# A change to a kernel

A Trainium2 kernel in raw Bass. Each change is traced through the code before it is run; then its result is given, and at the end why.

## The inputs

From the reference program:

~~~python
D_MODEL = 1024
BATCH = 1
SEQ = 512
DEPTH = 2
DEC_BATCH = 8
DEC_SEQ = 8
PAST_LEN = 2048
PAGE_SIZE = 128
N_A = DEPTH // 2
N_B = DEPTH - N_A
MEM_W = D_MODEL // 4
H_MEM = 4
MEM_HD = MEM_W // H_MEM
N_MEM = 256
RET_HD = 128
H_RET = (D_MODEL - MEM_W) // RET_HD
RET_W = H_RET * RET_HD
RET_CHUNK = 128
V_HD = 128
H_MLA = (D_MODEL - MEM_W) // V_HD
MLA_W = H_MLA * V_HD
Q_LORA = 384
KV_LORA = 256
NOPE = 128
ROPE = 64
Q_BLOCK = 128
D_FF = 4 * D_MODEL
ROPE_BASE = 10000.0
EPS = 1e-6
kernel_name = 'yoco_retention_mla_memory_decoder_step'
F32 = jnp.float32
~~~

The reference program's inputs, by name, type and shape:

~~~text
x_prompt: float32 [1, 512, 1024]
x_sample: float32 [8, 8, 1024]
mem_prompt: float32 [1, 256, 1024]
state_ret: float32 [1, 8, 6, 128, 128]
cache_mla: float32 [160, 128, 320]
cache_mem_k: float32 [2, 8, 256, 4, 64]
cache_mem_v: float32 [2, 8, 256, 4, 64]
page_table: int32 [8, 16]
a_norm1: float32 [1, 1024]
a_w_in: float32 [1, 1024, 3328]
a_w_out: float32 [1, 1024, 1024]
b_norm1: float32 [1, 1024]
b_w_in: float32 [1, 1024, 640]
b_q_norm: float32 [1, 384]
b_w_qb: float32 [1, 384, 1152]
b_w_out: float32 [1, 1024, 1024]
kv_norm: float32 [1024]
w_dkv: float32 [1024, 320]
kv_a_norm: float32 [256]
w_uk: float32 [6, 256, 128]
w_uv: float32 [6, 256, 128]
mem_norm: float32 [2, 1024]
w_mem_k: float32 [2, 1024, 256]
w_mem_v: float32 [2, 1024, 256]
mlp_norm: float32 [2, 1024]
w_up: float32 [2, 1024, 4096]
w_down: float32 [2, 4096, 1024]
final_norm: float32 [1024]
~~~

## The kernel

This version passes the check below. Parts that the changes do not touch are left out, as marked.

~~~python
from contextlib import ExitStack
import numpy as np
import concourse.bass as bass
from concourse import mybir
F32 = mybir.dt.float32
F32R = mybir.dt.float32r
I32 = mybir.dt.int32
ALU = mybir.AluOpType
ACT = mybir.ActivationFunctionType
AX = mybir.AxisListType.X
P = 128
D = 1024
KD = D // P
SEQ, NB, TS = 512, 8, 8
NS = NB * TS
ROWS = SEQ + NS
HALF = ROWS // 2
RT = SEQ // P
DEPTH = 2
H_MEM, MEM_HD, NMEM, MEM_W = 4, 64, 256, 256
H_RET, RET_W = 6, 768
H_MLA, Q_LORA, KV, NOPE, ROPE = 6, 384, 256, 128, 64
# ... lines 23 to 30 left out
DECAY = [float(1.0 - 2.0 ** (-5.0 - h)) for h in range(H_RET)]
TURNS = RT + 1 + H_MLA
MEM_UNITS = 2 * RT
UNITS = MEM_UNITS + RT * H_MLA
# ... lines 35 to 42 left out
CHUNK = 512
# ... lines 44 to 47 left out
M_OUT[0] = M_Z + 2 + 4 * H_RET
# ... lines 49 to 64 left out
A_XH = A_RES + ACTS
A_XL = A_XH + ACTS
A_MH = A_XL + ACTS
A_ML = A_MH + ACTS
# ... lines 69 to 71 left out
A_KT = A_WL + NSPLIT * KD * P * 4
A_MROW = A_KT + DEPTH * 2 * NMEM * 4
A_IDENT = A_MROW + DEPTH * 2 * 512 * 4
A_ONES = A_IDENT + 512
A_GAIN = A_ONES + 512
A_VEC = A_GAIN + 288
A_RSTD = A_VEC + 256
A_SS = A_RSTD + TILE
A_SQ = A_SS + TILE
A_T1 = A_SQ + TILE
A_T2 = A_T1 + TILE
# ... lines 83 to 88 stand in the diff
    def enter(self, i, lap):
        self.i, self.lap, self.at = i, lap, self.n
    def leave(self, laps):
        assert self.n - self.at == self.lap, (self.n - self.at, self.lap)
        self.n, self.i = self.at + laps * self.lap, None
    def value(self):
        return self.n if self.i is None else self.i * self.lap + self.n
def at(pos, i, lap=LAP):
# ... lines 97 to 99 left out
def build(nc, t, o):
    with ExitStack() as ctx:
# ... lines 102 to 105 left out
        def sem(name):
            return ctx.enter_context(nc.semaphore(name))
# ... lines 108 to 110 left out
        mh = sb("mh", [P, KD, ROWS], F32R, A_MH)
        ml = sb("ml", [P, KD, ROWS], F32R, A_ML)
# ... lines 113 to 115 left out
        kT = sb("kT", [P, DEPTH, 2, NMEM], F32, A_KT)
        mrow = sb("mrow", [P, DEPTH, 2, 2 * MEM_W], F32, A_MROW)
        ident = sb("ident", [P, P], F32, A_IDENT)
# ... lines 119 to 125 left out
        qm = sb("qm", [P, 2, ROWS], F32, A_QM)
# ... lines 127 to 141 left out
        maskA = takeA("maskA", [P, H_RET, P])
        maskS = takeA("maskS", [NS, H_RET, NS])
        qdec = takeA("qdec", [P, H_RET, P + NS])
        kdec = takeA("kdec", [P, 2 * H_RET])
# ... lines 146 to 182 left out
        for layer in range(DEPTH):
# ... lines 184 to 190 left out
            m["kc"] = tk(f"memkc{layer}", [P, 4, 2, MEM_W])
            m["vc"] = tk(f"memvc{layer}", [P, 4, 2, MEM_W])
# ... lines 193 to 197 left out
            m["OS"] = tk(f"memOS{layer}", [P, MEM_W])
# ... lines 199 to 206 left out
        CH = 8 * CKR * 4
# ... lines 208 to 210 left out
        mE = sb("mE", [P, 2, CHUNK], F32, A_XH + 2 * CH)
        mPT = sb("mPT", [P, 2, CHUNK], F32, A_RSTD)
# ... lines 213 to 221 left out
        ps = ctx.enter_context(nc.psum_tensor("ps", [P, 8, 512], F32))
# ... lines 223 to 245 left out
        ms_sc, ms_max, ms_exp, ms_ptr, ms_pt, ms_pv, ms_o, ms_otr, ms_hi, ms_lo = (
            sem(f"ms_{n}") for n in ("sc", "max", "exp", "ptr", "pt", "pv", "o", "otr", "hi", "lo"))
        s0_in = sem("s0_in")
        s_out = sem("s_out")
        r_rows, r_act, r_dve, r_kv, r_state, r_o = (
            sem(f"r_{n}") for n in ("rows", "act", "dve", "kv", "state", "o"))
        r_var, r_std, r_norm, r_back, r_mix, r_hi, r_lo = (
            sem(f"r_{n}") for n in ("var", "std", "norm", "back", "mix", "hi", "lo"))
        b_in, uk_in, uk_tr, uk_T = sem("b_in"), sem("uk_in"), sem("uk_tr"), sem("uk_T")
        c_done = sem("c_done")
        c_tr, c_row = sem("c_tr"), sem("c_row")
        qa_hi, qa_lo, qr_ready = sem("qa_hi"), sem("qa_lo"), sem("qr_ready")
        kv_ps, kv_act, kv_dve = sem("kv_ps"), sem("kv_act"), sem("kv_dve")
        ab_ps, l_q = sem("ab_ps"), sem("l_q")
        u_sc, u_max, u_exp, u_norm, u_tr, u_pt, u_pv, u_hi, u_lo = (
            sem(f"u_{n}") for n in ("sc", "max", "exp", "norm", "tr", "pt", "pv", "hi", "lo"))
        pg_in = [[sem(f"pg_in{n}_{bb}") for bb in range(2)] for n in range(5)]
        uv_in, uvs_in, table_in = sem("uv_in"), sem("uvs_in"), sem("table_in")
        l_tr, l_keys_act, l_keys_dve, l_new, l_probs, l_back, l_sc, l_max, l_exp, l_alpha, l_pv, l_o, l_fin = (
            sem(f"l_{n}") for n in ("tr", "keys_act", "keys_dve", "new", "probs", "back", "sc", "max", "exp", "alpha", "pv", "o", "fin"))
        uv_ps, uv_hi, uv_lo = sem("uv_ps"), sem("uv_hi"), sem("uv_lo")
        y_ready, y_rms, y_inv, y_tr, y_row_act, y_row_dve = sem("y_ready"), sem("y_rms"), sem("y_inv"), sem("y_tr"), sem("y_row_act"), sem("y_row_dve")
        left_ready, y_res, y_sq, y_ss, y_out_act = sem("left_ready"), sem("y_res"), sem("y_sq"), sem("y_ss"), sem("y_out_act")
        block = ctx.enter_context(nc.Block())
        n_out = [0]
        def chunk_step(n):
# ... lines 272 to 282 left out
            if 0 < n <= CHUNKS:
                t_order.append(("probs", n - 1, 0))
        t_order.append(("back", PAIRS - 1, 0))
        t_at = {what: x for x, what in enumerate(t_order)}
        def t_done(what):
            kind, n, u = what
# ... lines 289 to 296 stand in the diff
        def _(sp):
            def load(m, src, i=None, k=KD):
                if m >= NRAW or i is not None:
                    sp.wait_ge(wlo_ready, at(m - NRAW + 1, i))
                sp.dma_start(raw[:, m % NRAW, 0:k, :], src).then_inc(w_loaded[m % NRAW], 16)
            sp.dma_start(ident[:, :], t["c_ident"]).then_inc(mem_in, 16)
# ... lines 303 to 311 left out
            for h in range(H_RET):
# ... lines 313 to 357 left out
            for n in range(1, CHUNKS):
# ... lines 359 to 361 left out
                elif SLOT[n] == 4:
                    sp.wait_ge(out_dma, 16 * (2 * DEPTH + 2))
                    sp.wait_ge(u_sc, MEM_UNITS)
# ... lines 365 to 382 left out
        def _(pool):
# ... lines 384 to 416 left out
            for layer in range(DEPTH):
                for which, name in ((0, "mem_k"), (1, "mem_v")):
                    put(o[name][layer, 0].rearrange("(r p) h d -> p r (h d)", p=P),
                        mrow[:, layer, :, MEM_W * which:MEM_W * which + MEM_W])
            for h in range(H_RET):
# ... lines 422 to 429 left out
            pool.wait_ge(s_out, 32 * H_RET)
            pool.wait_ge(r_lo, H_RET)
# ... lines 432 to 443 left out
        def _(pe):
            mm = pe.matmul
            def dense(m, hi, lo, n=HALF, i=None, ready=None, k=None, part=None, half=None):
                k = k or k_tiles(m)
                part = part or range(k)
                if 0 in part and half != 1:
# ... lines 450 to 453 left out
                cols = ((0, 0),) if n != HALF else ((0, 0), (1, HALF)) if half is None else ((half, HALF * half),)
                for kk in part:
                    if ready is not None:
                        pe.wait_ge(ready[0], ready[1](kk))
                    for nth, (w, x) in enumerate(((wh, hi), (wh, lo), (wl, hi))):
                        for c, col in cols:
                            last = mm(ps[:, 2 * (m % 2) + c, 0:n], w[:, s, kk, :], x(kk, col, n),
                                      start=(kk == 0 and nth == 0), stop=(kk == k - 1 and nth == 2))
                if k - 1 in part:
                    last.then_inc(left_ready if half == 0 else acc_ready, 1)
# ... lines 464 to 492 left out
            mm(ps[:, 4, 0:NMEM], ones[:, :], ss[:, 0:NMEM], start=True, stop=True).then_inc(ss_ps, 1)
# ... lines 494 to 608 left out
            def ret_kv(h):
# ... lines 610 to 617 left out
                for half in range(2):
                    rows = slice(32 * half, 32 * half + 32)
                    mm(ps[rows, 7, 0:P], aTs[:, rows], vrs[:, :], start=True, stop=False)
                for b in range(NB // 2):
                    for half in range(2):
                        rows = slice(32 * half, 32 * half + 32)
                        last = mm(ps[rows, 7, 0:P], qexp[:, 4 * half + b, :], s0[:, 4 * half + b, :], start=False, stop=(b == NB // 2 - 1))
                last.then_inc(r_kv, 1)
            def ret_out(h):
                pe.wait_ge(r_state, h + 1)
                for n in range(RT):
                    last = mm(ps[:, 4, P * n:P * n + P], aT[:, n, :], vrow[:, n, :], start=True, stop=(n == 0))
                    if n:
                        last = mm(ps[:, 4, P * n:P * n + P], qd[:, P * n:P * n + P], st[:, n - 1, :], start=False, stop=True)
                last.then_inc(r_o, 1)
            def ret_back(h):
                pe.wait_ge(r_norm, h + 1)
                for n in range(RT):
                    pe.transpose(ps[:, 5, P * n:P * n + P], onorm[:, n, :], ident[:, :])
                pe.transpose(ps[:, 6, 0:NS], onorm[0:NS, RT, :], ident[0:NS, 0:NS]).then_inc(r_back, 1)
# ... lines 638 to 664 left out
            for h in range(1, H_RET):
                for part, (middle, end) in enumerate(((first_back if h == 1 else None, ret_rows), (None, ret_kv), (ret_out, None), (ret_back, None))):
                    z_tile(h, part, middle)
                    if (h, part) == (H_RET - 1, 3):
# ... lines 669 to 673 left out
            for k in range(2, 12):
                mem_step(0, k)
                if k in last_head:
                    last_head[k](H_RET - 1)
            def out_and_mlp(layer):
                if layer == 0:
                    pe.wait_ge(me_lo, RT)
                    pe.wait_ge(ms_lo, 2)
                    for part in (range(H_RET - 1), range(H_RET - 1, KD)):
                        for j in range(2):
                            dense(M_OUT[0] + j, tiles(mh), tiles(ml), ready=(r_lo, lambda kk: min(kk + 1, H_RET)), part=part)
                else:
                    pe.wait_ge(uv_lo, 1)
                    for j in range(2):
                        dense(M_OUT[1] + j, tiles(mh), tiles(ml), half=1)
                for j in range(2, KD):
                    dense(M_OUT[layer] + j, tiles(mh), tiles(ml))
                x0 = (8, 24)[layer]
                m0, h0 = M_MLP[layer], GROUP * NGROUP * layer
                def group(i, base):
# ... lines 694 to 700 left out
                    for j in range(KD - 1):
                        dense(m0 + base + GROUP + j, tiles(mh), tiles(ml), i=i, k=KD,
                              ready=(h_lo, lambda kk: at(h0 + base // 2 + kk + 1, i, GROUP)) if j == 0 else None)
                    for half in range(2):
                        dense(m0 + base + LAP - 1, tiles(mh), tiles(ml), i=i, k=KD, half=half)
# ... lines 706 to 716 left out
            for j in range(5):
                dense(M_BIN + j, tiles(mh), tiles(ml), ready=(mem_lo, lambda kk: 16 + kk + 1) if j == 0 else None)
# ... lines 719 to 748 left out
            def turn(n):
# ... lines 750 to 755 left out
                if n <= RT:
                    rows = P if n < RT else NS
                    for c in range(2):
                        pe.transpose(ps[0:rows, bank, P * c:P * c + P], cT[:, c, P * n:P * n + rows], ident[:, :])
                    pe.transpose(ps[0:rows, bank, 2 * P:2 * P + 64], krz[0:64, 0, P * n:P * n + rows], ident[0:64, 0:64]).then_inc(c_tr, 1)
                elif n < TURNS:
                    if n == RT + 1:
                        pe.wait_ge(uk_in, 32)
                    for c in range(2):
                        last = pe.transpose(ps[:, bank, P * c:P * c + P], uk[:, c, n - RT - 1, :], ident[:, :])
# ... lines 766 to 770 left out
            def key_or_value(e):
                if e >= 4:
                    pe.wait_ge((kv_act, kv_dve)[e % 2], (e - 4) // 2 + 1)
                for c in range(2):
                    if e < H_MLA:
                        last = mm(ps[:, e % 4, 0:SEQ], uk[:, c, e, :], cT[:, c, 0:SEQ], start=(c == 0), stop=(c == 1))
                    else:
                        r, half = (e - H_MLA) // 2, (e - H_MLA) % 2
                        last = mm(ps[:, e % 4, 0:3 * P], cT[:, c, P * r:P * r + P],
                                  uv[:, c, 3 * half:3 * half + 3, :].rearrange("p h v -> p (h v)"), start=(c == 0), stop=(c == 1))
# ... lines 781 to 783 left out
                    turn(k)
                key_or_value(k)
            pe.wait_ge(uk_T, H_MLA)
            for c in range(2):
                for h in range(H_MLA):
                    last = mm(ps[:, 6 + c, NS * h:NS * h + NS], ukT[:, h, P * c:P * c + P], qn[:, h, SEQ:ROWS], start=True, stop=True)
            last.then_inc(ab_ps, 1)
            pe.wait_ge(kv_act, ITEMS // 2)
            pe.wait_ge(kv_dve, ITEMS // 2)
            def unit_scores(q):
                if not 0 <= q < UNITS:
                    return
# ... lines 796 to 804 stand in the diff
                    keys = P * (i + 1)
                    mm(ps[:, q % 2, 0:keys], qn[:, h, P * i:P * i + P], kn[:, h, 0:keys], start=True, stop=False)
                    last = mm(ps[:, q % 2, 0:keys], qr[:, h // 2, P * i:P * i + P], krz[:, h % 2, 0:keys], start=False, stop=True)
                last.then_inc(u_sc, 1)
            def unit_turn(q):
                if not 0 <= q < UNITS:
                    return
                pe.wait_ge(u_norm, q + 1)
                if q:
# ... lines 814 to 822 stand in the diff
                last.then_inc(u_tr, 1)
            def unit_values(q):
# ... lines 825 to 839 stand in the diff
                        last = mm(ps[:, 3, 0:P], vrowB[:, j, P * h:P * h + P], mPT[:, q % 2, P * j:P * j + P], start=(j == 0), stop=(j == i))
                last.then_inc(u_pv, 1)
            def turned(kind, n, u=0):
                if (kind, n, u) not in t_at:
                    return
                x = t_at[kind, n, u]
# ... lines 846 to 848 left out
                if kind == "keys":
                    if u in (0, 2):
                        pe.wait_ge(pg_in[SLOT[n]][u // 2], 64 * SLOT[:n + 1].count(SLOT[n]))
                    for g in range(4):
                        bb, k, two = (4 * u + g) // 10, (4 * u + g) % 10 // 2, g % 2
                        rows = pages[SLOT[n]][bb][:, 2 * two:2 * two + 2, :].rearrange("p g n -> p (g n)")
                        last = pe.transpose(ps[:, bank, P * g:P * g + P], rows[:, P * k:P * k + P], ident[:, :])
                elif kind == "probs":
                    s = chunk_step(n)
                    pe.wait_ge(l_exp, s + 1)
                    for g in range(4):
                        last = pe.transpose(ps[:, bank, P * g:P * g + P], sE[:, s % 2, P * g:P * g + P], ident[:, :])
                elif kind == "new":
                    pe.wait_ge(l_exp, 5 * n + 1)
                    last = pe.transpose(ps[0:NEW, bank, 0:P], sE[:, n % 2, 0:NEW], ident[:, :])
                else:
                    pe.wait_ge(l_fin, n + 1)
                    for c in range(2):
                        last = pe.transpose(ps[:, bank, P * c:P * c + P], sO[:, P * c:P * c + P], ident[:, :])
                last.then_inc(l_tr, 1)
            def new_scores(n):
# ... lines 870 to 875 left out
                for c in range(3):
                    for bb in range(2):
                        kk = cT[:, c, SEQ:ROWS] if c < 2 else krz[:, 0, SEQ:ROWS]
                        last = mm(ps[64 * bb:64 * bb + HT, 6, 0:NEW], qs[:, c, 2 * pair + bb, :], kk, start=(c == 0), stop=(c == 2))
                last.then_inc(l_sc, 1)
            def page_scores(n):
# ... lines 882 to 888 left out
                for odd in range(2):
                    for c in range(3):
                        for bb in range(2):
                            x = 10 * bb + 2 * (2 * odd + c)
                            last = mm(ps[64 * bb:64 * bb + HT, 6, :].rearrange("p (g o k) -> p o g k", g=2, o=2)[:, odd],
# ... lines 894 to 896 left out
            def new_values(n):
# ... lines 898 to 903 left out
                for bb in range(2):
                    last = mm(ps[64 * bb:64 * bb + 64, 7, 0:KV], sPT[0:NEW, s % 2, 0, 64 * bb:64 * bb + 64], crow[0:NS, RT, 0:KV],
                              start=True, stop=True)
                last.then_inc(l_pv, 1)
            def page_values(n):
# ... lines 909 to 913 left out
                for g in range(4):
                    for bb in range(2):
                        last = mm(ps[64 * bb:64 * bb + 64, 7, 0:KV], sPT[:, s % 2, g, 64 * bb:64 * bb + 64], pages[SLOT[n]][bb][:, g, 0:KV],
                                  start=(g == 0), stop=(g == 3))
                last.then_inc(l_pv, 1)
            for n in range(-1, CHUNKS + 2):
                turned("keys", n, 0)
                page_scores(n - 1)
                turned("keys", n, 1)
                turned("keys", n, 2)
                page_values(n - 2)
                unit_values(2 * (n - 1))
                if n % 4 == 1:
                    turned("new", n // 4)
                unit_turn(2 * (n - 1) + 1)
                turned("keys", n, 3)
                unit_scores(2 * n + 1)
                new_scores(n)
                new_values(n - 1)
                turned("keys", n, 4)
                unit_scores(2 * (n + 1))
                if n % 4 == 2 and n > 2:
                    turned("back", n // 4 - 1)
# ... lines 937 to 943 stand in the diff
            dense(M_OUT[1] + 1, tiles(mh), tiles(ml), half=0)
            pe.wait_ge(uvs_in, 32)
            pe.wait_ge(l_back, PAIRS)
            pe.wait_ge(l_exp, 5 * PAIRS)
            for h in range(H_MLA):
                for c in range(2):
                    last = mm(ps[:, 6, NS * h:NS * h + NS], uvs[:, c, h, :], ols[:, c, h, :], start=(c == 0), stop=(c == 1))
            last.then_inc(uv_ps, 1)
            out_and_mlp(1)
            for first, stop in ((0, 2), (2, RT + 1)):
# ... lines 954 to 956 left out
                for r in range(first, stop):
                    rows = P if r < RT else NS
                    last = mm(ps[0:rows, 7, 64 * r:64 * r + 64], ss[:, P * r:P * r + rows], ones[:, 0:64], start=True, stop=True)
# ... lines 960 to 962 left out
                for n in range(2 * first, 2 * stop):
# ... lines 964 to 967 left out
                    for j in range(4):
                        last = pe.transpose(ps[0:rows, (n + 4) % 7, P * j:P * j + P], ytmp[:, 4 * g + j, P * r:P * r + rows], ident[:, :])
                    last.then_inc(y_tr, 1)
        @block.scalar
        def _(act):
            own = Count(act_own)
            def do(ins, count=own):
                ins.then_inc(count.sem, 1)
                count.n += 1
                act.wait_ge(count.sem, count.value())
            C = {s: Count(s) for s in (whi_ready, x_hi, sq_ready, h_hi, std_ready, mem_hi, kv_rows, gate_tanh, me_exp, me_pt,
                                       me_hi, ms_kT, ms_exp, ms_pt, ms_hi, r_act, r_std, r_hi, qa_hi,
                                       kv_act, u_exp, u_pt, u_hi, l_keys_act, l_new, l_exp, l_alpha, uv_hi, y_ready, y_rms, y_row_act, y_sq)}
            f = act.activation
            def w_head(m, i=None):
# ... lines 983 to 986 left out
                do(f(wh[:, m % 2, 0:k, :], raw[:, m % NRAW, 0:k, :], ACT.Copy), C[whi_ready])
# ... lines 988 to 997 left out
            def head(dst, src, g, count):
                do(f(dst, src, ACT.Copy, scale=gain[:, g:g + 1]), count)
# ... lines 1000 to 1003 left out
            for kk in range(KD):
                act.wait_ge(xT_taken, kk // 2 + 1)
                squares(memT[:, kk, :], NMEM)
                head(mh[:, kk, 0:NMEM], memT[:, kk, :], G_MEM + kk, C[mem_hi])
            w_head(0)
            root(1, D, rstd[:, 0:NMEM], NMEM)
            for kk in range(KD):
                head(mh[:, kk, NMEM:2 * NMEM], memT[:, kk, :], G_MEM + KD + kk, C[mem_hi])
# ... lines 1012 to 1017 left out
            for j in range(2):
                w_head(M_Z + j + 1)
                for m in range(4 * j, 4 * j + 4):
                    act.wait_ge(kv_rows_ps, m + 1)
                    col = MEM_W * (m % 4 // 2) + P * (m % 2)
                    do(f(mrow[:, m // 4, :, col:col + P], ps[:, 6 + m % 2, 0:2 * P].rearrange("p (r d) -> p r d", r=2), ACT.Copy), C[kv_rows])
            def mem_step(layer, k):
# ... lines 1025 to 1035 left out
                if 0 <= u < 2 * RT:
# ... lines 1037 to 1039 left out
                    do(f(mb["PT"][:, u % 2], ps[:, 2, :].rearrange("p (r c) -> p r c", r=2), ACT.Copy), C[me_pt])
                if k >= 4 and k % 2 == 0 and k < 2 * RT + 4:
                    i = (k - 4) // 2
                    act.wait_ge(me_pv, u0 + 2 * i + 2)
                    do(f(mh[:, 6:8, P * i:P * i + P], ps[:, 3, 0:2 * P].rearrange("p (b r) -> p b r", b=2), ACT.Copy), C[me_hi])
            def sample_keys(layer, b):
# ... lines 1046 to 1048 left out
                do(f(mem[layer]["kcT"][b % 4][:, :, :], ps[:, 4 + b % 2, :].rearrange("p (j m) -> p j m", j=2), ACT.Copy), C[ms_kT])
# ... lines 1050 to 1054 left out
            def sample_turn(layer, g):
                act.wait_ge(ms_ptr, 2 * layer + g + 1)
                do(f(mem[layer]["PTS"][:, :, :], ps[:, 7, 0:256].rearrange("p (r c) -> p r c", r=2), ACT.Copy), C[ms_pt])
            def sample_heads(layer, g):
                act.wait_ge(ms_otr, 2 * layer + g + 1)
                for a in range(2):
                    for j in range(2):
                        src = ps[64 * a:64 * a + 64, 7, P * j:P * j + P].rearrange("p (b h t) -> p b h t", b=4, h=H_MEM)[:, :, 2 * j + a, :]
                        dst = mh[64 * a:64 * a + 64, 6 + j, SEQ + 32 * g:SEQ + 32 * g + 32].rearrange("p (b t) -> p b t", b=4)
                        do(f(dst, src, ACT.Copy), C[ms_hi])
            def ret_rows(h):
                act.wait_ge(r_rows, h + 1)
                do(f(krow[:, :, :], ps[:, 4, :].rearrange("p (n d) -> p n d", n=RT), ACT.Copy, scale=kdec[:, h:h + 1]))
                do(f(vrow[:, :, :], ps[:, 5, :].rearrange("p (n d) -> p n d", n=RT), ACT.Copy), C[r_act])
# ... lines 1069 to 1073 left out
            def ret_back(h):
                act.wait_ge(r_mix, h + 1)
                do(f(mh[:, h, :], t1[:, :], ACT.Copy), C[r_hi])
# ... lines 1077 to 1104 left out
            for h in range(1, H_RET):
                for part, (middle, end) in enumerate(((first_back if h == 1 else None, ret_rows), (None, ret_kv), (ret_out, None), (ret_back, None))):
                    z_tile(h, part, middle)
                    if (h, part) == (H_RET - 1, 3):
# ... lines 1109 to 1113 left out
            for k in range(2, 12):
# ... lines 1115 to 1117 left out
                if k in last_head:
                    last_head[k](H_RET - 1)
            def out_and_mlp(layer, g_next):
# ... lines 1121 to 1129 left out
                def group(base, i=None):
                    last = i is None
                    for j in range(GROUP):
                        act.wait_ge(acc_free, at(m0 + base + j + 1, i))
                        do(f(t2[:, :], t1[:, :], ACT.Square))
                        do(f(mh[:, j, :], t2[:, :], ACT.Copy), C[h_hi])
                        w_head(m0 + base + j + 2, i)
                    for j in range(KD):
                        m = m0 + base + GROUP + j
                        if last and m == M_END - 1:
                            for c in range(2):
# ... lines 1141 to 1145 left out
                                do(f(ytmp[:, j, part], res[:, j, part], ACT.Copy, scale=gain[:, G_FIN + j:G_FIN + j + 1]), C[y_ready])
                        elif last:
# ... lines 1148 to 1151 left out
                            else:
                                do(f(ytmp[:, j, :], res[:, j, :], ACT.Copy, scale=gain[:, G_FIN + j:G_FIN + j + 1]), C[y_ready])
# ... lines 1154 to 1164 left out
            for m in range(M_KV, M_QB):
                if m > M_KV:
                    w_head(m + 1)
                for kk in range(3 * (m - M_KV), min(3 * (m - M_KV) + 3, KD)):
                    head(mh[:, kk, :], res[:, kk, :], G_B1 + kk, C[mem_hi])
# ... lines 1170 to 1212 left out
            for e in range(0, ITEMS, 2):
                act.wait_ge(kv_ps, e + 1)
                if e < H_MLA:
                    do(f(kn[:, e, :], ps[:, e % 4, 0:SEQ], ACT.Copy), C[kv_act])
                else:
                    r, half = (e - H_MLA) // 2, (e - H_MLA) % 2
                    do(f(vrowB[:, r, 3 * P * half:3 * P * half + 3 * P], ps[:, e % 4, 0:3 * P], ACT.Copy), C[kv_act])
            def unit_exp(q):
                if not 0 <= q < UNITS:
                    return
                act.wait_ge(u_max, q + 1)
                if q >= 2:
                    act.wait_ge(u_tr, q - 1)
                v = 16 * (q % 2)
                if q < MEM_UNITS:
                    for b in range(2):
                        do(f(mE[:, q % 2, 256 * b:256 * b + 256], ps[:, q % 2, 256 * b:256 * b + 256], ACT.Exp,
                             bias=vec[:, v + 4 + b:v + 5 + b], scale=MEM_SCALE, accum_out=vec[:, v + 8 + b:v + 9 + b]),
                           C[u_exp] if b else own)
                else:
                    keys = P * ((q - MEM_UNITS) // H_MLA + 1)
                    do(f(mE[:, q % 2, 0:keys], ps[:, q % 2, 0:keys], ACT.Exp, bias=vec[:, v + 4:v + 5], scale=MLA_SCALE,
                         accum_out=vec[:, v + 8:v + 9]), C[u_exp])
            def unit_turn(q):
                if not 0 <= q < UNITS:
                    return
                act.wait_ge(u_tr, q + 1)
                if q >= 2:
                    act.wait_ge(u_pv, q - 1)
# ... lines 1242 to 1256 stand in the diff
                x = t_at["keys", n, u]
                act.wait_ge(l_tr, x + 1)
                if n >= 2:
                    act.wait_ge(l_sc, chunk_step(n - 2) + 1)
                do(f(cTs[n % 2][:, 4 * u:4 * u + 4, :], ps[:, 4 + x % 2, :].rearrange("p (g k) -> p g k", g=4), ACT.Copy), C[l_keys_act])
            def new_probs(n):
# ... lines 1263 to 1268 left out
                do(f(sPT[0:NEW, s % 2, 0, :], ps[0:NEW, 4 + x % 2, 0:P], ACT.Copy), C[l_new])
# ... lines 1270 to 1298 left out
            unit_values(UNITS - 1)
# ... lines 1300 to 1303 left out
            do(f(mh[:, 0:H_MLA, SEQ:ROWS], ps[:, 6, 0:H_MLA * NS].rearrange("p (h r) -> p h r", h=H_MLA), ACT.Copy), C[uv_hi])
            out_and_mlp(1, None)
            for first, stop in ((0, 2), (2, RT + 1)):
# ... lines 1307 to 1312 left out
                for r in range(first, stop):
                    rows = P if r < RT else NS
                    act.wait_ge(y_tr, 2 * r + 2)
                    do(f(yrow[r][0:rows, 512:D], ps[0:rows, (2 * r + 5) % 7, :], ACT.Copy, scale=vec[0:rows, 56 + r:57 + r]), C[y_row_act])
# ... lines 1317 to 1319 left out
        def _(dve):
            own = Count(dve_own)
            def do(ins, count=own):
                ins.then_inc(count.sem, 1)
                count.n += 1
                dve.wait_ge(count.sem, count.value())
            C = {s: Count(s) for s in (wlo_ready, acc_free, xT_taken, sq_used, mem_lo, x_lo, h_lo,
                                       me_max, me_norm, me_lo, ms_q, ms_max, ms_o, ms_lo, r_dve, r_state, r_var, r_norm, r_mix, r_lo,
                                       c_done, c_row, qa_lo, qr_ready, uk_T, kv_dve, l_q, u_max, u_norm, u_lo,
                                       l_keys_dve, l_probs, l_back, l_max, l_o, l_fin, uv_lo, y_inv, y_row_dve, y_res, y_ss)}
            tt, stt, ts, copy = dve.tensor_tensor, dve.scalar_tensor_tensor, dve.tensor_scalar, dve.tensor_copy
            def w_tail(m, i=None):
                dve.wait_ge(whi_ready, at(m + 1, i))
                k = k_tiles(m)
                do(tt(wl[:, m % 2, 0:k, :], raw[:, m % NRAW, 0:k, :], wh[:, m % 2, 0:k, :].bitcast(F32), ALU.subtract), C[wlo_ready])
            def tail(dst, src, g, hi, count):
                do(stt(dst, src, gain[:, g:g + 1], hi.bitcast(F32), ALU.mult, ALU.subtract), count)
            def add_squares(first, n=ROWS):
                dve.wait_ge(sq_ready, C[sq_used].n + 1)
                if first is None:
                    do(tt(ss[:, 0:n], ss[:, 0:n], sq[:, 0:n], ALU.add), C[sq_used])
# ... lines 1341 to 1347 left out
            def scaled(m, out, r):
                dve.wait_ge(acc_ready, m + 1)
                do(tt(halves(out), acc(m), halves(r), ALU.mult), C[acc_free])
# ... lines 1351 to 1353 left out
            def memory_tail(layer, kk):
                dve.wait_ge(mem_hi, KD * layer + kk + 1)
                c = NMEM * layer
                tail(ml[:, kk, c:c + NMEM], memT[:, kk, :], G_MEM + 8 * layer + kk, mh[:, kk, c:c + NMEM], C[mem_lo])
# ... lines 1358 to 1370 left out
            for m in range(M_MEM, M_Z):
# ... lines 1372 to 1376 left out
                dst = kT[:, m // 4, m % 2, :] if m % 4 < 2 else vT[:, 2 * (m // 4) + m % 2, :]
                do(tt(dst, ps[:, 2 * (m % 2), 0:NMEM], rstd[:, 0:NMEM], ALU.mult), C[acc_free])
# ... lines 1379 to 1383 left out
            do(tt(ropeC[:, :], ropeC[:, :], rstd[:, :], ALU.mult))
            do(tt(ropeS[:, :], ropeS[:, :], rstd[:, :], ALU.mult))
            for j in range(2):
                w_tail(M_Z + j + 1)
                scaled(M_Z + j, qm[:, j, :], rstd[:, :])
            def mem_queries(layer):
                qb = mem[layer]["qblk"]
                for a in range(2):
                    for j in range(2):
                        h = 2 * j + a
                        do(copy(qb[64 * a:64 * a + 64, j, :, TS * h:TS * h + TS],
                                qm[64 * a:64 * a + 64, j, SEQ:ROWS].rearrange("p (b t) -> p b t", t=TS)),
                           C[ms_q] if a and j else own)
            def mem_step(layer, k):
# ... lines 1398 to 1403 left out
                if k >= 5 and k % 2 and k < 2 * RT + 4:
                    i = (k - 5) // 2
                    dve.wait_ge(me_hi, RT * layer + i + 1)
                    do(tt(ml[:, 6:8, P * i:P * i + P], ps[:, 3, 0:2 * P].rearrange("p (b r) -> p b r", b=2),
                          mh[:, 6:8, P * i:P * i + P].bitcast(F32), ALU.subtract), C[me_lo])
                u = k - 1
                if 0 <= u < 2 * RT:
# ... lines 1411 to 1414 left out
                    do(tt(E, E, vec[:, v + 12:v + 14].unsqueeze(2).to_broadcast([P, 2, NMEM]), ALU.mult), C[me_norm])
# ... lines 1416 to 1422 left out
            def sample_norm(layer, g):
                dve.wait_ge(ms_pv, 2 * layer + g + 1)
                do(ts(mem[layer]["OS"][:, :], ps[:, 7, 256:256 + MEM_W], vec[:, 35:36], None, ALU.mult), C[ms_o])
# ... lines 1426 to 1535 left out
            def out_and_mlp(layer, g_next):
# ... lines 1537 to 1546 left out
                def group(base, i=None):
                    last = i is None
                    for j in range(GROUP):
# ... lines 1550 to 1553 left out
                        do(tt(ml[:, j, :], t2[:, :], mh[:, j, :].bitcast(F32), ALU.subtract), C[h_lo])
                        w_tail(m + 2, i)
                    for j in range(KD):
                        m = m0 + base + GROUP + j
                        if last and m == M_END - 1:
                            for c in range(2):
                                dve.wait_ge(*((acc_ready, M_END) if c else (left_ready, 2 * NGROUP + 2)))
                                part = slice(HALF * c, HALF * c + HALF)
                                do(tt(res[:, j, part], res[:, j, part], ps[:, 2 * (m % 2) + c, 0:HALF], ALU.add), C[y_res])
                                dve.wait_ge(y_sq, c + 1)
                                do(tt(ss[:, part], ss[:, part], sq[:, part], ALU.add), C[y_ss])
# ... lines 1565 to 1582 left out
            def rotary(m, outs, r, signal):
                dve.wait_ge(acc_ready, m + 1)
                do(tt(halves(t1[:, :]), acc(m), halves(ropeCb[:, :]), ALU.mult))
                for a in range(4):
                    b = 32 * (a ^ 1)
                    do(tt(halves(t2[32 * a:32 * a + 32, :]), acc(m)[b:b + 32], halves(ropeSb[b:b + 32, :]), ALU.mult), C[acc_free] if a == 3 else own)
                do(tt(t1[:, :], t1[:, :], t2[:, :], ALU.add))
                for nth, (out, a, b) in enumerate(outs):
                    do(tt(out, t1[a:b, :], r[a:b, :], ALU.mult), signal if nth == len(outs) - 1 else own)
            dve.wait_ge(b_in, 16 * 4)
            for m in range(M_KV, M_QB):
                if m > M_KV:
                    w_tail(m + 1)
                for kk in range(3 * (m - M_KV), min(3 * (m - M_KV) + 3, KD)):
                    dve.wait_ge(mem_hi, 16 + kk + 1)
                    tail(ml[:, kk, :], res[:, kk, :], G_B1 + kk, mh[:, kk, :], C[mem_lo])
# ... lines 1599 to 1610 left out
                else:
                    scaled(m, qm[:, m - M_BIN - 3, :], rstd[:, :])
# ... lines 1613 to 1647 left out
            for k in range(ITEMS):
# ... lines 1649 to 1655 left out
                if k % 2:
# ... lines 1657 to 1659 left out
                    else:
                        r, half = (k - H_MLA) // 2, (k - H_MLA) % 2
                        do(copy(vrowB[:, r, 3 * P * half:3 * P * half + 3 * P], ps[:, k % 4, 0:3 * P]), C[kv_dve])
            do(dve.memset(qs[64:P, 2, :, :], 0.0))
            do(dve.memset(qs[0:64, 3, :, :], 0.0))
            def rope_queries(half, which):
                for a in range(2):
                    do(copy(qs[64 * half:64 * half + 64, which, :, :].rearrange("p b (j a t) -> p a j b t", a=2, t=TS)[:, a],
                            qr[64 * a:64 * a + 64, :, SEQ:ROWS].rearrange("p j (b t) -> p j b t", t=TS)))
            def latent_queries(half, which, c, count=own):
                rows, src = (slice(0, P), slice(0, P)) if half is None else (slice(64 * half[0], 64 * half[0] + 64), slice(64 * half[1], 64 * half[1] + 64))
# ... lines 1671 to 1681 left out
            def unit_max(q):
                if not 0 <= q < UNITS:
                    return
                v = 16 * (q % 2)
                dve.wait_ge(u_sc, q + 1)
                if q < MEM_UNITS:
                    do(dve.reduce_max(vec[:, v:v + 2], ps[:, q % 2, :].rearrange("p (b m) -> p b m", b=2), AX))
                    do(ts(vec[:, v + 4:v + 6], vec[:, v:v + 2], -MEM_SCALE, None, ALU.mult), C[u_max])
                else:
                    i = (q - MEM_UNITS) // H_MLA
                    last = ps[:, q % 2, P * i:P * i + P]
                    do(tt(last, last, diag[:, :], ALU.add))
                    do(dve.reduce_max(vec[:, v:v + 1], ps[:, q % 2, 0:P * (i + 1)], AX))
                    do(ts(vec[:, v + 4:v + 5], vec[:, v:v + 1], -MLA_SCALE, None, ALU.mult), C[u_max])
            def unit_norm(q):
                if not 0 <= q < UNITS:
                    return
                v = 16 * (q % 2)
                dve.wait_ge(u_exp, q + 1)
                if q < MEM_UNITS:
                    do(dve.reciprocal(vec[:, v + 12:v + 14], vec[:, v + 8:v + 10]))
                    E = mE[:, q % 2, :].rearrange("p (b m) -> p b m", b=2)
                    do(tt(E, E, vec[:, v + 12:v + 14].unsqueeze(2).to_broadcast([P, 2, NMEM]), ALU.mult), C[u_norm])
                else:
                    do(dve.reciprocal(vec[:, v + 12:v + 13], vec[:, v + 8:v + 9]))
# ... lines 1707 to 1722 stand in the diff
                x = t_at["keys", n, u]
                dve.wait_ge(l_tr, x + 1)
                if n >= 2:
                    dve.wait_ge(l_sc, chunk_step(n - 2) + 1)
                do(copy(cTs[n % 2][:, 4 * u:4 * u + 4, :], ps[:, 4 + x % 2, :].rearrange("p (g k) -> p g k", g=4)), C[l_keys_dve])
            def probs(n):
# ... lines 1729 to 1735 left out
            def back(n):
                x = t_at["back", n, 0]
                dve.wait_ge(l_tr, x + 1)
                dve.wait_ge(u_pv, MEM_UNITS)
# ... lines 1740 to 1744 left out
            def sample_max(s):
                dve.wait_ge(l_sc, s + 1)
                width = CHUNK if s % 5 else NEW
                if s % 5 == 0:
                    do(tt(ps[:, 6, 0:NEW], ps[:, 6, 0:NEW], newmask[:, s // 5, :], ALU.add))
# ... lines 1750 to 1791 left out
            unit_values(UNITS - 1)
# ... lines 1793 to 1797 left out
            do(tt(ml[:, 0:H_MLA, SEQ:ROWS], ps[:, 6, 0:H_MLA * NS].rearrange("p (h r) -> p h r", h=H_MLA),
                  mh[:, 0:H_MLA, SEQ:ROWS].bitcast(F32), ALU.subtract), C[uv_lo])
# ... lines 1800 to 1810 left out
def constants():
    f = np.float32
    def rope_tables(half, heads):
        pos = np.concatenate([np.arange(SEQ), np.tile(PAST + np.arange(TS), NB)]).astype(f)
        inv = (f(10000.0) ** (-np.arange(half, dtype=f) / f(half))).astype(f)
# ... lines 1816 to 1827 left out
    same = (r[:, None] // TS == r[None, :] // TS) & (r[None, :] >= r[:, None])
# ... lines 1829 to 1837 left out
    row = np.arange(P)
# ... lines 1839 to 1847 left out
_OUTS = [("y_p", (1, SEQ, D)), ("y_s", (NB, TS, D)), ("ret_p", (1, 1, H_RET, P, P)), ("ckr_p", (1, SEQ, CKR)),
         ("mem_k", (DEPTH, 1, NMEM, H_MEM, MEM_HD)), ("mem_v", (DEPTH, 1, NMEM, H_MEM, MEM_HD)),
         ("ret_s", (1, NB, H_RET, P, P)), ("ckr_s", (NB, TS, CKR))]
# ... lines 1851 to 1864 left out
~~~

## The check

Each version is built for the chip and then run in the instruction-level simulator with its race detector on. The run must end, and the outputs must be finite and agree with the reference within bounds. A version can fail by a data race, a semaphore race, a deadlock, NaN or inf, wrong values, a read of memory that it has not written, or a refusal by the build. The simulator fills memory that was never written with NaN and refuses most reads of bytes that still belong to an earlier tile.

## Change 1, to the kernel above

~~~diff
--- before.py
+++ after.py
@@ -83,6 +83,10 @@
 A_QM = A_T2 + TILE
 A_FREE = A_QM + 2 * TILE
 SB_END = 229344
+def unit_place(q):
+    if q < MEM_UNITS:
+        return q // 2, H_RET + q % 2
+    return (q - MEM_UNITS) // H_MLA, (q - MEM_UNITS) % H_MLA
 class Count:
     def __init__(self, sem):
         self.sem, self.n, self.lap, self.i, self.at = sem, 0, 0, None, 0
@@ -289,8 +293,6 @@
             if kind == "keys":
                 return (l_keys_dve, n + 1) if u == 3 else (l_keys_act, 4 * n + min(u, 3) + 1)
             return {"new": l_new, "probs": l_probs, "back": l_back}[kind], n + 1
-        def evicted(q):
-            return (q + 1) // 2 if q < MEM_UNITS else MEM_UNITS // 2 + q - MEM_UNITS + 1
         def wcols(w, col, k=KD):
             return w[0:k * P, col:col + P].rearrange("(k p) n -> p k n", p=P)
         @block.sync
@@ -796,9 +798,9 @@
                 if q >= 2:
                     pe.wait_ge(u_exp, q - 1)
                 if q < MEM_UNITS:
-                    i, a = q // 2, q % 2
-                    for b in range(2):
-                        last = mm(ps[:, q % 2, 256 * b:256 * b + 256], qm[64 * a:64 * a + 64, b, P * i:P * i + P],
+                    i, b = q // 2, q % 2
+                    for a in range(2):
+                        last = mm(ps[:, q % 2, 256 * a:256 * a + 256], qm[64 * a:64 * a + 64, b, P * i:P * i + P],
                                   kT[64 * a:64 * a + 64, 1, b, :], start=True, stop=True)
                 else:
                     i, h = (q - MEM_UNITS) // H_MLA, (q - MEM_UNITS) % H_MLA
@@ -814,9 +816,9 @@
                     pe.wait_ge(u_pt, q)
                 if q < MEM_UNITS:
                     for r in range(2):
-                        for b in range(2):
-                            last = pe.transpose(ps[:, 2, P * (2 * r + b):P * (2 * r + b) + P],
-                                                mE[:, q % 2, 256 * b + P * r:256 * b + P * r + P], ident[:, :])
+                        for a in range(2):
+                            last = pe.transpose(ps[:, 2, P * (2 * r + a):P * (2 * r + a) + P],
+                                                mE[:, q % 2, 256 * a + P * r:256 * a + P * r + P], ident[:, :])
                 else:
                     for j in range((q - MEM_UNITS) // H_MLA + 1):
                         last = pe.transpose(ps[:, 2, P * j:P * j + P], mE[:, q % 2, P * j:P * j + P], ident[:, :])
@@ -825,15 +827,14 @@
                 if not 0 <= q < UNITS:
                     return
                 pe.wait_ge(u_pt, q + 1)
-                if evicted(q - 1):
-                    pe.wait_ge(u_lo, evicted(q - 1))
+                if q:
+                    pe.wait_ge(u_lo, q)
                 if q < MEM_UNITS:
-                    a = q % 2
-                    for b in range(2):
-                        h = a + 2 * b
-                        for r in range(2):
-                            last = mm(ps[64 * a:64 * a + 64, 3, P * b:P * b + P], mrow[:, 1, r, MEM_W + 64 * h:MEM_W + 64 * h + 64],
-                                      mPT[:, q % 2, 256 * r + P * b:256 * r + P * b + P], start=(r == 0), stop=(r == 1))
+                    for r in range(2):
+                        for a in range(2):
+                            h = a + 2 * (q % 2)
+                            last = mm(ps[64 * a:64 * a + 64, 3, 0:P], mrow[:, 1, r, MEM_W + 64 * h:MEM_W + 64 * h + 64],
+                                      mPT[:, q % 2, 256 * r + P * a:256 * r + P * a + P], start=(r == 0), stop=(r == 1))
                 else:
                     i, h = (q - MEM_UNITS) // H_MLA, (q - MEM_UNITS) % H_MLA
                     for j in range(i + 1):
@@ -937,7 +938,7 @@
                 unit_turn(2 * n)
                 turned("probs", n - 1)
                 unit_values(2 * (n - 1) + 1)
-            pe.wait_ge(u_lo, evicted(UNITS - 1))
+            pe.wait_ge(u_lo, UNITS)
             pe.wait_ge(ms_lo, 4)
             dense(M_OUT[1], tiles(mh), tiles(ml), half=0)
             turned("back", PAIRS - 1)
@@ -1242,15 +1243,11 @@
                 keys = CHUNK if q < MEM_UNITS else P * ((q - MEM_UNITS) // H_MLA + 1)
                 do(f(mPT[:, q % 2, 0:keys], ps[:, 2, 0:keys], ACT.Copy), C[u_pt])
             def unit_values(q):
-                if not 0 <= q < UNITS or (q < MEM_UNITS and q % 2 == 0):
+                if not 0 <= q < UNITS:
                     return
                 act.wait_ge(u_pv, q + 1)
-                if q < MEM_UNITS:
-                    i = q // 2
-                    do(f(mh[:, 6:8, P * i:P * i + P], ps[:, 3, 0:2 * P].rearrange("p (b r) -> p b r", b=2), ACT.Copy), C[u_hi])
-                else:
-                    i, h = (q - MEM_UNITS) // H_MLA, (q - MEM_UNITS) % H_MLA
-                    do(f(mh[:, h, P * i:P * i + P], ps[:, 3, 0:P], ACT.Copy), C[u_hi])
+                i, h = unit_place(q)
+                do(f(mh[:, h, P * i:P * i + P], ps[:, 3, 0:P], ACT.Copy), C[u_hi])
             def keys(n, u):
                 if not 0 <= n < CHUNKS:
                     return
@@ -1707,16 +1704,11 @@
                     E = mE[:, q % 2, 0:P * ((q - MEM_UNITS) // H_MLA + 1)]
                     do(ts(E, E, vec[:, v + 12:v + 13], None, ALU.mult), C[u_norm])
             def unit_values(q):
-                if not 0 <= q < UNITS or (q < MEM_UNITS and q % 2 == 0):
+                if not 0 <= q < UNITS:
                     return
-                dve.wait_ge(u_hi, evicted(q))
-                if q < MEM_UNITS:
-                    i = q // 2
-                    do(tt(ml[:, 6:8, P * i:P * i + P], ps[:, 3, 0:2 * P].rearrange("p (b r) -> p b r", b=2),
-                          mh[:, 6:8, P * i:P * i + P].bitcast(F32), ALU.subtract), C[u_lo])
-                else:
-                    i, h = (q - MEM_UNITS) // H_MLA, (q - MEM_UNITS) % H_MLA
-                    do(tt(ml[:, h, P * i:P * i + P], ps[:, 3, 0:P], mh[:, h, P * i:P * i + P].bitcast(F32), ALU.subtract), C[u_lo])
+                dve.wait_ge(u_hi, q + 1)
+                i, h = unit_place(q)
+                do(tt(ml[:, h, P * i:P * i + P], ps[:, 3, 0:P], mh[:, h, P * i:P * i + P].bitcast(F32), ALU.subtract), C[u_lo])
             def keys(n, u):
                 if not 0 <= n < CHUNKS:
                     return
~~~

### Trace

1. The hunks in order.
 - `unit_place(q)` is added: `(q // 2, H_RET + q % 2)` for memory units, `(i, h)` for the rest.
 - `evicted` is removed.
 - PE `unit_scores`: index b is now fixed by `q % 2` and the loop runs over a. It touches bank `q % 2`, `qm` and `kT`.
 - PE `unit_turn`: the transposes loop over a. Bank 2, `mE`.
 - PE `unit_values`: it waits for `u_lo` at q, and both halves of bank 3 partitions are written at columns 0:128. It reads `mrow` and `mPT`.
 - PE tail: waits for `u_lo` at `UNITS`.
 - ACT and DVE `unit_values`: one eviction per unit, `mh` and `ml` at chunk h, with `u_hi` and `u_lo` counted per unit.

2. Constants: `RT = 4`, `MEM_UNITS = 8`, `UNITS = 8 + 24 = 32`. `unit_place(0) = (0, 6)`, `unit_place(1) = (0, 7)`, `unit_place(7) = (3, 7)`, `unit_place(8) = (0, 0)`, `unit_place(31) = (3, 5)`. Indices 6 and 7 stay inside `KD = 8`.

3. Do the heads still agree through the pipeline? Head h is at `qm` partitions 64a, index b, with h = a + 2b. For q = 1, b = 1: scores for a = 0 and 1 are heads 2 and 3, at columns 0:256 and 256:512. `unit_max`, `unit_exp` and `unit_norm` handle two 256-column groups and do not care which heads they are. `unit_turn` puts (r, a) at column 128(2r + a), and ACT copies all 512 columns to `mPT`. The values read `mPT` at `256 * r + P * a` with `h = a + 2 * (q % 2)`, again heads 2 and 3. Their output is at partitions 64a, evicted to `mh[:, 7, ...]`. Formerly head h landed at partition 64a, chunk 6 + b: the same place. The arithmetic is consistent for q = 0 (heads 0, 1) and q = 7 (i = 3, heads 2, 3) as well.

4. Does interleaving two accumulation groups in bank 3 clear written-bits wrongly? The order is (r0,a0), (r0,a1), (r1,a0), (r1,a1). The a = 0 group writes partitions 0:64, quadrants 0 and 1; the a = 1 group writes 64:128, quadrants 2 and 3. A start clears only the quadrants it writes, so the second start leaves the first group's bits set. Both have K = 128, so the pair differs in column tile, not row tile; different column tiles may use one bank. Nothing is lost here.

5. Semaphores. PE unit 0 values skip the wait (`if q:`) and increment `u_pv` to 1. ACT waits `u_pv` at 1 and increments `u_hi` to 1. DVE waits `u_hi` at q + 1 = 1 and increments `u_lo` to 1. PE unit 1 waits `u_lo` at 1 before it overwrites bank 3, columns 0:128. Unit 8 waits 8, unit 31 waits 31, and the tail waits 32. Each count is reached once per unit on each engine, so both evictions of bank 3 precede the next write. The ACT read and the DVE read of bank 3 are ordered by `u_hi`.

6. Could the new `u_lo` wait hang? PE issues `unit_values(2 * (n - 1))` well before `unit_values(2 * (n - 1) + 1)`, and ACT and DVE need only the earlier one's `u_pv`. The ACT and DVE call loops are left out, though their last printed call is `unit_values(UNITS - 1)`. The printed lines show no cycle. Whether an unseen line still names `evicted` cannot be told.

7. Eviction now also occurs for even q, so `mh[:, 6, 0:128]` is first written at q = 0. The projection reads of `mh` lie before `kv_ps` and ACT's item copies on the in-order PE, and ACT waits `u_pv`, raised by a still later matmul. That write is ordered.

8. Score matmuls. The old loop held a fixed: for q = 0 both matmuls used partitions 0:64, and for q = 1 both used 64:128. They shared a row tile within a bank, while the change of row tile came with a change of bank (`q % 2`).
 The new loop for q = 0 issues:
 - a = 0: `qm[0:64, 0, 0:128]` and `kT[0:64, 1, 0, :]`, output `ps[:, 0, 0:256]`;
 - a = 1: `qm[64:128, 0, 0:128]` and `kT[64:128, 1, 0, :]`, output `ps[:, 0, 256:512]`.
 K = 64 in both. The operand start partition fixes the row tile, so these are row tiles 0 and 64, and both outputs cover all four quadrants of bank 0.

9. Does PE queue order keep them apart? The Trainium skill's TensorE page says that small-K matmuls in distinct row groups run concurrently, starting about 4 ns apart, although they start and end in program order. The PSUM page says that different row tiles cannot access the same bank at the same time, that software must synchronise them, and that two TensorE writes from different row tiles of one tiling mode into one bank × quadrant raise `PSUM_COLLISION`. Disjoint columns do not help, because the conflict is by bank × quadrant. The measured error appears at four or more fp32 columns; here there are 256.

10. Is there any wait between the two? The body is `for a in range(2): last = mm(...)`, with `last.then_inc(u_sc, 1)` only after the loop. `pe.wait_ge(u_exp, q - 1)` stands before both. No semaphore or other-engine step comes between a = 0 and a = 1, and the second LDWEIGHTS targets a different row group, so it may be pulled ahead. Nothing closes the suspicion.

11. Do other trips repeat it? q = 1 writes bank 1 from row tiles 0 and 64; q = 7 writes bank 1 likewise. All eight memory units have the pair. The attention branch uses `krz[:, h % 2, ...]` over all 128 partitions, so it has no row tiles at 64. The transposes in `unit_turn` read all 128 partitions of `mE`, one full-height tile.

12. Operand legality: the partition starts 0 and 64 are legal, 256 fp32 columns fit a bank, and both inputs of each matmul start at the same partition. SBUF is unchanged. Nothing here makes the build refuse.

13. Weighing: head mapping, accumulation groups and eviction counts all close. The one open fault is the pair of unsynchronised matmuls from row tiles 0 and 64 into one bank and the same quadrants, first met at memory unit 0. The values would be right if they ran serially, so the expected failure is a PSUM bank conflict reported as a race. The remaining doubt is whether the detector models row-tile concurrency within PE.

Verdict before the run: it fails with a data race (chance of passing: 13 in 100).

### Result

The version failed with a data race.

~~~text
PsumBankConflict: PSUM bank conflict (core 0): PE WRITE(ps) and the earlier PE WRITE(ps) both use PSUM bank 0, partitions 0-31, and nothing orders them: the earlier instruction is PE instruction #6075 and engine PE is only synchronized with PE instructions through #6062. PSUM collision: two Tensor Engine matmuls from different row tiles (stationary operands at SBUF partitions 0 and 64, tiling mode 64x128) write the same PSUM bank quadrant (partitions 0-127 and 0-127) without ordering. The PE array runs different row tiles of one tiling mode concurrently; on trn2 this is NRT error 1004 (PSUM_COLLISION) at 4 or more fp32 columns per matmul and silently wrong sums at 1-2 columns.
Prior Instruction I-7622 :  PE Matmult wait:S[kv_dve]>=7 out=[dt.float32@ps_set:[[4096, 128], [1, 256]]] in=[dt.float32@kT_57_set+512:[[1024, 64], [1, 256]], dt.float32@qm_67_set:[[1152, 64], [1, 128]]] start_tensor_calc=True stop_tensor_calc=True tile_size=(64, 128) tile_position=(0, 0) 
Current Instruction I-7623 :  PE Matmult out=[dt.float32@ps_set+256:[[4096, 128], [1, 256]]] in=[dt.float32@kT_57_set+66048:[[1024, 64], [1, 256]], dt.float32@qm_67_set+73728:[[1152, 64], [1, 128]]] start_tensor_calc=True stop_tensor_calc=True tile_size=(64, 128) tile_position=(64, 0)  update:S[u_sc]++1
~~~

## Trying a fix

Step 10 found this fault: I-7622 and I-7623 are the a = 0 and a = 1 score matmuls of q = 0, row tiles 0 and 64, both in bank 0. PE is synchronized only through #6062, before #6075. A repair must make the second matmul wait for the first's completion.

~~~diff
--- before.py
+++ after.py
@@ -258,4 +258,5 @@
         b_in, uk_in, uk_tr, uk_T = sem("b_in"), sem("uk_in"), sem("uk_tr"), sem("uk_T")
         c_done = sem("c_done")
+        u_tile = sem("u_tile")
         c_tr, c_row = sem("c_tr"), sem("c_row")
         qa_hi, qa_lo, qr_ready = sem("qa_hi"), sem("qa_lo"), sem("qr_ready")
@@ -803,4 +804,7 @@
                         last = mm(ps[:, q % 2, 256 * a:256 * a + 256], qm[64 * a:64 * a + 64, b, P * i:P * i + P],
                                   kT[64 * a:64 * a + 64, 1, b, :], start=True, stop=True)
+                        if a == 0:
+                            last.then_inc(u_tile, 1)
+                            pe.wait_ge(u_tile, q + 1)
                 else:
                     i, h = (q - MEM_UNITS) // H_MLA, (q - MEM_UNITS) % H_MLA
~~~

The a = 0 matmul raises `u_tile` on completion, and PE waits for q + 1 before a = 1, so the two row tiles no longer overlap. Units come in ascending order, one increment each, and each later increment follows the wait, so the count neither hangs nor races. `u_sc` keeps its counts. The value matmuls are full-height column tiles. What remains is one more semaphore against the limit and a fault in the evictions that the stop hid; both look unlikely. Chance of passing: 90 in 100.

The patched version passed the check.

The run confirms that the ordered pair clears the conflict and that no further fault shows; the patched version was not run on a chip. The patch cures the fault: the `u_tile` increment rides on the a = 0 matmul, so the wait is for its completion. It gives up the overlap of the two row tiles in each memory unit. The wait is one repair and not the only one, as the try's "must" suggests: outputs in different banks would also keep the rule. The head grouping and the eviction per unit stay. The printed lines show no other place to mend.

## Why change 1 failed

The deciding rule is in the Trainium skill's PSUM page and in the message: different row tiles must not write one bank and quadrant at the same time, and software has to order them. Before the change, `a` was fixed within a unit, and the `u_exp` wait guarded each reuse of a bank. A chip would be harmed: the page measures error 1004 for such pairs at this width. This kernel was not run on one.

The trace in hindsight. The forecast was right, and steps 8 to 10 decided it. Steps 6 and 7 rested partly on left-out lines, namely the ACT and DVE call loops. The result settles step 13's doubt whether the detector models row tiles inside PE. The patched version keeps the bank 3 grouping of step 4 and the eviction counts of step 5, so the check raises no objection to them.

To carry over. When a loop over matmuls that use only part of the 128 rows (K of 64 or less) is reordered, list for each pair with no wait between them the operands' start partition and the output's bank and quadrants. A pair from different row tiles of one tiling mode into one bank and quadrant needs a wait that covers the first matmul's completion or an explicit drain between them, or one of the outputs moved to another bank or quadrant, even with disjoint columns and in-order issue.
